# A change to a kernel

A Trainium2 kernel in raw Bass. Each change is traced through the code before it is run; then its result is given, and at the end why.

## The inputs

From the reference program:

~~~python
D_MODEL = 2048
BATCH = 1
SEQ = 256
DEPTH = 1
HEAD_DIM = 128
MIX_WIDTH = D_MODEL
A_WIDTH = MIX_WIDTH // 2
B_WIDTH = MIX_WIDTH - A_WIDTH
A_HEADS = A_WIDTH // HEAD_DIM
B_SUB_DIM = HEAD_DIM // 2
B_HEADS = B_WIDTH // (2 * B_SUB_DIM)
B_VDIM = 2 * B_SUB_DIM
IN_WIDTH = 3 * A_WIDTH + 3 * B_WIDTH
D_FF = 5632
ROPE_THETA = 500000.0
ROPE_FRACTION = 4
DILATED_PATTERNS = ((128, 1), (512, 4), (2048, 16))
Q_BLOCK = 128
EPS = 1e-6
kernel_name = "hybrid_dilated_diff_macaron_block"
_drawn_inputs = setup_inputs
def setup_inputs(seed: int = 0) -> dict:
    key = jax.random.key(seed)
    ks = jax.random.split(key, 20)
    f32 = jnp.float32
    def nrm(k, shape, scale):
        return jax.random.normal(k, shape, f32) * scale
    def gain(k, shape):
        return 1.0 + 0.02 * jax.random.normal(k, shape, f32)
    return {
        "x": jax.random.normal(ks[0], (BATCH, SEQ, D_MODEL), f32),
        "ffn1_norm": gain(ks[1], (DEPTH, D_MODEL)),
        "ffn1_w_in": nrm(ks[2], (DEPTH, D_MODEL, 2 * D_FF), D_MODEL ** -0.5),
        "ffn1_w_out": nrm(ks[3], (DEPTH, D_FF, D_MODEL), D_FF ** -0.5),
        "mix_norm": gain(ks[4], (DEPTH, D_MODEL)),
        "w_in": nrm(ks[5], (DEPTH, D_MODEL, IN_WIDTH), D_MODEL ** -0.5),
        "a_q_norm": gain(ks[6], (DEPTH, HEAD_DIM)),
        "a_k_norm": gain(ks[7], (DEPTH, HEAD_DIM)),
        "b_q_norm": gain(ks[8], (DEPTH, B_SUB_DIM)),
        "b_k_norm": gain(ks[9], (DEPTH, B_SUB_DIM)),
        "lambda_q1": nrm(ks[10], (DEPTH, B_SUB_DIM), 0.1),
        "lambda_k1": nrm(ks[11], (DEPTH, B_SUB_DIM), 0.1),
        "lambda_q2": nrm(ks[12], (DEPTH, B_SUB_DIM), 0.1),
        "lambda_k2": nrm(ks[13], (DEPTH, B_SUB_DIM), 0.1),
        "a_out_norm": gain(ks[14], (DEPTH, HEAD_DIM)),
        "b_out_norm": gain(ks[15], (DEPTH, B_VDIM)),
        "w_out": nrm(ks[16], (DEPTH, MIX_WIDTH, D_MODEL), MIX_WIDTH ** -0.5),
        "ffn2_norm": gain(ks[17], (DEPTH, D_MODEL)),
        "ffn2_w_in": nrm(ks[18], (DEPTH, D_MODEL, 2 * D_FF), D_MODEL ** -0.5),
        "ffn2_w_out": nrm(ks[19], (DEPTH, D_FF, D_MODEL), D_FF ** -0.5),
    }
def setup_inputs(seed=0):
    import zlib
    import numpy as np
    out = dict(_drawn_inputs(seed))
    spreads = {}
    factors = {'ffn1_norm': 4.724,
     'a_q_norm': 5.378,
     'a_k_norm': 5.477,
     'b_q_norm': 6.316,
     'b_k_norm': 5.483,
     'lambda_q1': 200.0,
     'a_out_norm': 99.676,
     'b_out_norm': 123.568,
     'ffn2_norm': 26.12,
     'lambda_q2': 59.568,
     'lambda_k2': 26.12}
    for name, (base, spread) in spreads.items():
        noise = np.random.default_rng([zlib.crc32(name.encode()), seed]).standard_normal(out[name].shape)
        drawn = base * np.exp(spread * noise) if base else spread * noise
        out[name] = __import__('jax').numpy.asarray(drawn.astype(out[name].dtype))
    for name, factor in factors.items():
        out[name] = (out[name] * factor).astype(out[name].dtype)
    return out
~~~

## The kernel

This version passes the check below. Parts that the changes do not touch are left out, as marked.

~~~python
from contextlib import ExitStack
import numpy as np
import concourse.bass as bass
from concourse import mybir
ALU = mybir.AluOpType
ACT = mybir.ActivationFunctionType
F32 = mybir.dt.float32
F32R = mybir.dt.float32r
I32 = mybir.dt.int32
AX_X = mybir.AxisListType.X
P = 128
SEQ = 256
# ... lines 13 to 17 left out
NC = 512
KT = 4
# ... lines 20 to 31 left out
UK = 2
PARTS_D = [KT] * (KD // KT)
UNITS_D = 2 * len(PARTS_D)
FFN_ITERS = FF // NC
# ... lines 36 to 38 left out
KS = 4
K_PLAIN = KD - 2 * KS
IN_LOOPS = FFN_ITERS - 1
IN_PAIRS = IN_LOOPS // 2
# ... lines 43 to 53 stand in the diff
B_HEADS = B_GROUPS * HEADS_C
SEG = 3 * len(PARTS_D)
S_BLOCKS = (2, 5, 8, 10)
ENDS = (7, 9)
# ... lines 58 to 62 left out
LONG_RAW = ((0, 0, 0), (0, 2, 0), (2, 0, 0), (TSLOT, 0, 1), (2, 2, 0), (1, 2, 0), (TSLOT, 0, 3), (1, 0, 2), (3, 0, 0),
            (3, 2, 0), (2, 0, 0), (0, 2, 4), (2, 2, 0), (3, 0, 0), (3, 2, 0))
SHORT_RAW = LONG_RAW[:X3] + ((3, 0, 0), (TSLOT, 0, 4), (3, 2, 0))
PERIODS = ((0, 0, (3, 4)), (0, 1, (6, 7)), (0, 2, (9, 10)), (1, 0, (0, 1)), (1, 1, (3,)), (1, 2, (4,)), (1, 3, (6,)))
N_LONG = 4
OUT_ENDS = OUT_FIRST + N_LONG * LONG + (len(PERIODS) - N_LONG) * SHORT
# ... lines 69 to 75 stand in the diff
    return OUT_FIRST + LONG * min(m, N_LONG) + SHORT * max(m - N_LONG, 0)
def out_source(v):
    if v < OUT_FIRST:
        return v // 2, v % 2 * UK, 1, 0
# ... lines 80 to 82 left out
    m = max(m for m in range(len(PERIODS)) if period_at(m) <= v)
    w = v - period_at(m)
    slot, k0, made = (LONG_RAW if m < N_LONG else SHORT_RAW)[w]
    late = m < N_LONG and w >= X5
    return slot, k0, 2 + m + (0 if slot < 2 else min(m, N_LONG) + late), made and 4 * m + made
PROJ_ORDER = [(c, j) for j in range(3) for c in (0, 1)] + [(2, 0), (2, 1), (2, 2), (0, 3), (1, 3), (2, 3)] + [(3, j) for j in range(4)]
PROJ_BANK = (0, 1, 2, 1)
LANDED = np.cumsum([[0] * RAW, [2 + IN_LOOPS] * RAW, OUT_LANDED, [GROUPS * SEG // RAW] * RAW, [len(PARTS_D)] * RAW,
                    [2 + IN_LOOPS] * RAW, OUT_LANDED], axis=0).tolist()
UNITS_IN = IN_FIRST + IN_LOOPS * IN_UNITS
UNIT = np.cumsum([0, UNITS_IN, OUT_UNITS, 2 * GROUPS * SEG, 8 * len(PARTS_D), UNITS_IN, OUT_UNITS]).tolist()
READS = np.cumsum([[0, 0, 0], [FFN_ITERS, 0, 0], [2, 2, 0], [6, 6, 0], [1, 2, 1], [FFN_ITERS, 0, 0], [2, 2, 0]], axis=0).tolist()
IN1, OUT1, QKV, PROJ, IN2, OUT2 = range(6)
# ... lines 96 to 118 left out
def hybrid_layer_kernel(nc, x, ffn1_norm, ffn1_w_in, ffn1_w_out, mix_norm, w_in, a_q_norm, a_k_norm, b_q_norm,
# ... lines 120 to 125 left out
    with ExitStack() as ctx:
        def sb(name, shape, dt=F32, stack=ctx):
            return stack.enter_context(nc.sbuf_tensor(name, shape, dt))
        def sem(name):
            return ctx.enter_context(nc.semaphore(name))
        cst = sb("cst", [P, P + N_ROPE])
        x_sb = sb("x_sb", [P, TT, D])
        rows = sb("rows", [P, 2, TT, NC])
# ... lines 134 to 153 left out
        with ExitStack() as sums:
            b_11 = sb("b_11", [P, KS, NC], F32, sums)
            s_hi = sb("s_hi", [P, 4, KS, P], F32R, sums)
            b_21 = sb("b_21", [P, KS, NC], F32, sums)
            b_22 = sb("b_22", [P, KS, NC], F32, sums)
            b_12 = sb("b_12", [P, KS, NC], F32, sums)
            t_1 = sb("t_1", [P, KS, NC], F32, sums)
            act_raw = sb("act_raw", [P, IN_LOOPS * KT, SEQ], F32, sums)
        s_raw = t_1[:, :, :].rearrange("p k (f s) -> p f k s", s=P)
        t_raw = rows[:, 0, :, :]
        s_out_raw = rows[:, 1, :, :].rearrange("p t (f k s) -> p (t f) k s", k=UK, s=P)
        s_out_rows = rows[:, 1, :, :].rearrange("p t (f s) -> p (t f) s", s=UK * P)
# ... lines 166 to 193 left out
        acc = [ctx.enter_context(nc.psum_tensor(f"acc{i}", [P, TT, NC], F32)) for i in range(2)]
        turn = [ctx.enter_context(nc.psum_tensor(f"turn{i}", [P, TT * NC], F32)) for i in range(2)]
# ... lines 196 to 200 left out
        partial = [turn[1][:, i * NC:(i + 1) * NC] for i in range(2)]
        product = {1: partial[0], 5: partial[1], 6: turn[0][:, 0:NC], 7: turn[0][:, NC:2 * NC]}
        banks = acc + [turn[1][:, :].rearrange("p (t n) -> p t n", n=NC)]
        ident = cst[:, 0:P]
        at = P
        rope = []
        for half in (16, 8):
# ... lines 208 to 232 left out
        lo_ready = sem("lo_ready")
        units_used = sem("units_used")
# ... lines 235 to 244 left out
        act_hi_ready = sem("act_hi_ready")
        act_ready = sem("act_ready")
        s_raw_ready = sem("s_raw_ready")
# ... lines 248 to 253 stand in the diff
        u_added = sem("u_added")
        x_added = sem("x_added")
        up_ready = sem("up_ready")
# ... lines 257 to 288 left out
        def in_raw(piece):
            if piece < B11:
                return w_raw[:, piece, :, :]
            return {B11: b_11, B12: b_12, B21: b_21, B22: b_22, T1: t_1}[piece][:, :, :]
        def paired(i, half):
            return lambda per, first=0: i * (2 * per) + (half * per + first)
# ... lines 295 to 305 left out
        def _(sp):
            def load(src, col, k0, count, slot, freed=None):
                if freed is not None:
                    sp.wait_ge(lo_ready, freed)
                sp.dma_start(w_raw[:, slot % RAW, 0:count, :],
# ... lines 311 to 317 left out
            def load_in(src, s_in, i, first=False, pieces=tuple(FREED)):
                base = UNIT[s_in] + IN_FIRST
                for piece in pieces:
                    if not first:
                        sp.wait_ge(lo_ready, i * IN_UNITS + (base + FREED[piece]))
                    elif piece < B11:
                        sp.wait_ge(lo_ready, UNIT[s_in] + 2 * (piece + len(PARTS_D) + 1))
                    elif s_in == IN2:
                        sp.wait_ge(units_used, UNIT[s_in])
                    up = piece in (U0, U1, B12, B22)
                    col = (0 if first else i * NC) + ((1 if first else 2) * NC + up * FF)
                    if piece in (B11, B12, B21, B22):
                        k0 = K_PLAIN + (KS if piece in (B21, B22) else 0)
                        sp.dma_start(in_raw(piece), src[:, k0:k0 + KS, bass.ds(col, NC)]
                                     ).then_inc(block_landed[piece - B11], 16)
                    else:
                        load(src, col, piece % 2 * KT, KT, piece)
            def ffn(w1, w2, s_in, s_out, gain):
                gate_up = tiled(w1)
                if s_in == IN2:
                    load_first(gate_up, s_in)
                    load_in(gate_up, s_in, 0, True)
                with sp.Fori(0, IN_LOOPS - 1) as i:
                    load_in(gate_up, s_in, i)
                down = tiled(w2)
                for slot in range(RAW):
                    load(down, slot // 2 * NC, slot % 2 * KT, KT, slot, UNIT[s_out] - IN_UNITS + FREED[slot])
                for m, (p, g, js) in enumerate(PERIODS[:N_LONG]):
# ... lines 346 to 353 left out
                if gain is not None:
                    sp.wait_ge(act_ready, ROUNDS)
                    sp.wait_ge(s_raw_ready, S_GROUPS)
                    sp.dma_start(gain_row[:, :], gain.to_broadcast([P, D])).then_inc(gain_landed, 16)
                a, b = 2 * NC, 3 * NC
                prev = UNIT[s_out] + period_at(N_LONG - 1)
                j, k = S_BLOCKS[PERIODS[N_LONG][1]] * KT, PERIODS[N_LONG][2][0] * KT
# ... lines 361 to 364 left out
                for m in range(N_LONG, len(PERIODS)):
                    at = UNIT[s_out] + period_at(m)
                    n = 0 if s_out == OUT1 else 1
# ... lines 368 to 374 stand in the diff
            gate_up1 = tiled(ffn1_w_in)
            half = NC // 2
            sp.dma_start(x_sb[:, :, 0:half], x_dram[:, :, 0:half]).then_inc(x_half_landed, 16)
            sp.dma_start(w_raw[:, 0, 0:UK, :], gate_up1[:, 0:UK, 0:NC]).then_inc(w_half_landed[0], 16)
            sp.dma_start(x_sb[:, :, half:NC], x_dram[:, :, half:NC]).then_inc(x_landed[0], 16)
            sp.dma_start(w_raw[:, 0, UK:KT, :], gate_up1[:, UK:KT, 0:NC]).then_inc(raw_landed[0], 16)
            for c in range(1, 4):
                cols = slice(c * NC, (c + 1) * NC)
                sp.dma_start(x_sb[:, :, cols], x_dram[:, :, cols]).then_inc(x_landed[c], 16)
                if c == 1:
                    sp.dma_start(w_raw[:, 1, 0:UK, :], gate_up1[:, KT:KT + UK, 0:NC]).then_inc(w_half_landed[1], 16)
                    sp.dma_start(w_raw[:, 1, UK:KT, :], gate_up1[:, KT + UK:2 * KT, 0:NC]).then_inc(raw_landed[1], 16)
                else:
                    load(gate_up1, 0, KT * c, KT, c)
            load_first(gate_up1, IN1, RAW, RAW + 2)
            load_in(gate_up1, IN1, 0, True, (B11, B12))
            load_first(gate_up1, IN1, RAW + 2, RAW + 3)
            load_in(gate_up1, IN1, 0, True, (B22, B21))
            load_first(gate_up1, IN1, RAW + 3)
            load_in(gate_up1, IN1, 0, True, (G0,))
            sp.dma_start(cst[:, P:P + N_ROPE], consts[:, P + TT * SEQ:N_CONST]).then_inc(const_landed, 16)
            for gain, dst in ((a_q_norm, g_aq), (a_k_norm, g_ak), (a_out_norm, g_ao), (b_out_norm, g_bo),
                              (b_q_norm, g_bq), (b_k_norm, g_bk)):
                sp.dma_start(dst, gain.to_broadcast([P, gain.shape[1]])).then_inc(const_landed, 16)
            for n, gain in enumerate((a_q_norm, a_k_norm)):
                sp.dma_start(gain_col[:, n:n + 1], gain.rearrange("o d -> d o")).then_inc(const_landed, 16)
            for n, gain in enumerate((b_q_norm, b_k_norm)):
                for c in range(2):
                    sp.dma_start(gain_col[SUB * c:SUB * (c + 1), TT + n:TT + n + 1],
                                 gain.rearrange("o d -> d o")).then_inc(const_landed, 16)
            for n, vec in enumerate((lambda_q1, lambda_k1, lambda_q2, lambda_k2)):
                sp.dma_start(lam_in[:, n, :], vec.to_broadcast([P, SUB])).then_inc(const_landed, 16)
            load_in(gate_up1, IN1, 0, True, (G1, U0, U1))
            ffn(ffn1_w_in, ffn1_w_out, IN1, OUT1, mix_norm)
            qkv_w = tiled(w_in)
            for g in range(GROUPS):
# ... lines 411 to 417 left out
                if g == 0:
                    sp.wait_ge(units_used, UNIT[QKV])
                    sp.dma_start(mask[:, :, :], consts[:, P:P + TT * SEQ]
                                 .rearrange("p (t s) -> p t s", t=TT)).then_inc(mask_landed, 16)
            sp.wait_ge(rows_ready, ROWS[R_MIX] - UNREADY)
            sp.dma_start(gain_row[:, :], ffn2_norm.to_broadcast([P, D])).then_inc(gain_landed, 16)
# ... lines 424 to 426 left out
            ffn(ffn2_w_in, ffn2_w_out, IN2, OUT2, None)
            for c in range(3):
                wait_read(sp, OUT2, c)
                sp.dma_start(out_dram[:, :, c * NC:(c + 1) * NC],
                             x_sb[:, :, c * NC:(c + 1) * NC]).then_inc(stored, 16)
            for t in range(TT):
                sp.wait_ge(last_rows, t + 1)
                sp.dma_start(out_dram[:, t, 3 * NC:4 * NC], x_sb[:, t, 3 * NC:4 * NC]).then_inc(stored, 16)
            sp.wait_ge(stored, 80)
        @block.tensor
        def _(pe):
            def unit(u, k0, count, lhs, bank, first, last, halves=False):
                pe.wait_ge(lo_ready, u + 1)
                slot = u % RING
                for kk in range(count):
                    for t in range(TT):
                        hi, lo = (a[:, k0 + kk, t * P:(t + 1) * P] for a in lhs)
                        o = banks[bank][:, t, :]
# ... lines 445 to 450 left out
                mm.then_inc(units_used, 1)
# ... lines 452 to 460 left out
            def turn_rows(r, buf, split, pair=None, copied=None):
# ... lines 462 to 467 left out
                for k in range(4):
                    for t in range(TT):
                        mm = nc.tensor.transpose(turn4[pair][:, k, t * P:(t + 1) * P],
                                                 rows[:, buf, t, k * P:(k + 1) * P], ident)
# ... lines 472 to 484 left out
            def in_unit(s_in, u0, half, v, k0, bank, begun, stop):
                pe.wait_ge(lo_ready, u0 + v + 1)
                slot = (UNIT[s_in] + IN_FIRST + half * IN_UNITS + v) % RING
                for kk in range(UK):
                    for t in range(TT):
                        hi, lo = (a[:, k0 + kk, t * P:(t + 1) * P] for a in h)
                        o = banks[bank][:, t, :]
# ... lines 492 to 494 left out
                mm.then_inc(units_used, 1)
            def form(s_in, u0, half, p, lhs, o, start, stop):
                for v in (p, p + 1):
                    pe.wait_ge(lo_ready, u0 + v + 1)
                    slot = (UNIT[s_in] + IN_FIRST + half * IN_UNITS + v) % RING
                    for kk in range(UK):
                        at = UK * (v - p) + kk
                        hi, lo = (a[:, at, :] for a in lhs)
                        nc.tensor.matmul(o, hi, w_hi[:, slot, kk, :], start=start and at == 0, stop=False)
                        nc.tensor.matmul(o, hi, w_lo[:, slot, kk, :], start=False, stop=False)
                        mm = nc.tensor.matmul(o, lo, w_hi[:, slot, kk, :], start=False, stop=stop and at == KS - 1)
                    mm.then_inc(units_used, 1)
            def block_of(half, t):
                k0 = K_PLAIN + half * KS
                return tuple(a[:, k0:k0 + KS, t * P:(t + 1) * P] for a in h)
# ... lines 510 to 518 left out
            def early_unit(v, split, count):
# ... lines 520 to 523 left out
                pe.wait_ge(lo_ready, v + 1)
                early_pass(v, w_lo, h_hi, range(UK)).then_inc(units_used, 1)
            def first_unit():
# ... lines 527 to 537 left out
                pe.wait_ge(lo_ready, 1)
                early_pass(0, w_lo, h_hi, range(1, UK)).then_inc(units_used, 1)
            def hidden_first(s_in, r0):
                u0 = UNIT[s_in]
                bank_wait(s_in, 0, 0)
                if s_in == IN1:
# ... lines 544 to 560 left out
            def hidden(s_in, i, half, r0, n):
                at = paired(i, half)
                u0 = at(IN_UNITS, UNIT[s_in] + IN_FIRST)
                bank_wait(s_in, 0, at(1, 1))
                for v in range(P1):
# ... lines 566 to 568 left out
                if s_in == IN2:
                    pe.wait_ge(bank_free[2], READS[s_in][2])
                form(s_in, u0, half, P1, block_of(0, 0), partial[0], True, True)
                form(s_in, u0, half, P5, sum_of(1), partial[1], True, True)
                in_unit(s_in, u0, half, UP0, 0, 1, False, False)
                form(s_in, u0, half, P2, block_of(1, 0), banks[0][:, 0, :], False, True)
                in_unit(s_in, u0, half, UP1, UK, 1, True, False)
# ... lines 576 to 584 stand in the diff
                pe.wait_ge(lo_ready, u + 1)
                slot = u % RING
                for kk in range(UK):
                    hi, lo = (a[:, kk, :] for a in lhs)
# ... lines 589 to 591 left out
                mm.then_inc(units_used, 1)
# ... lines 593 to 597 left out
            def period(s_out, n, m):
                p, g, js = PERIODS[m]
                u0 = UNIT[s_out] + period_at(m)
                j = S_BLOCKS[g]
                begin, end = g == 0, m in (N_LONG - 2, len(PERIODS) - 1)
# ... lines 603 to 608 left out
                if m == 0:
                    pe.wait_ge(partial_added, IN_LOOPS * (n + 1))
# ... lines 611 to 615 left out
                out_form(u0 + Q2, out_block(j, 1, 0), banks[0][:, 0, :], opens, False)
# ... lines 617 to 627 left out
                out_form(u0 + Q3, out_sum(g, 4), banks[1][:, 0, :], opens, False)
# ... lines 629 to 632 left out
                if m >= N_LONG:
                    plain(X3, js[0], 0, 1)
                    out_form(u0 + SHORT_Q4, out_block(j, 1, 1), banks[0][:, 1, :], False, False)
# ... lines 636 to 642 left out
                out_form(u0 + Q4, out_block(j, 1, 1), banks[0][:, 1, :], False, closes)
# ... lines 644 to 646 left out
            def down(s_out, r0, n, turns):
# ... lines 648 to 656 left out
                for m in range(len(PERIODS)):
# ... lines 658 to 665 left out
            def ffn(s_in, s_out, r0, n, final):
                hidden_first(s_in, r0)
                with pe.Fori(0, IN_PAIRS) as i:
# ... lines 669 to 713 left out
            def attention_step(s):
# ... lines 715 to 727 left out
                if turned_at(s):
# ... lines 729 to 731 left out
                    for k in range(4):
                        for t in range(TT):
                            mm = nc.tensor.transpose(turn4[0][:, k, t * P:(t + 1) * P],
                                                     rows[:, g % 2, t, k * P:(k + 1) * P], ident)
                    mm.then_inc(rows_turned, 1)
            def project(n):
# ... lines 738 to 742 left out
                elif v == 0:
# ... lines 744 to 758 left out
            ffn(IN1, OUT1, ROWS[R_FFN1], 0, False)
# ... lines 760 to 779 left out
            ffn(IN2, OUT2, ROWS[R_FFN2], 1, True)
        @block.scalar
        def _(act):
            def split_hi(stage, first, last, parts):
                for v in range(first, last):
# ... lines 785 to 788 left out
                    if u >= RING:
                        act.wait_ge(units_used, u - RING + 1)
# ... lines 791 to 793 left out
            def split_in_hi(s_in, i, half, n, first, last):
                at = paired(i, half)
                for v in range(first, last):
# ... lines 797 to 803 stand in the diff
                        act.wait_ge(block_landed[piece - B11], at(16, (IN_LOOPS * n + 1) * 16))
                    act.wait_ge(units_used, at(IN_UNITS, UNIT[s_in] + IN_FIRST + v - RING + 1))
                    slot = (UNIT[s_in] + IN_FIRST + half * IN_UNITS + v) % RING
                    nc.scalar.activation(w_hi[:, slot, :, :], in_raw(piece)[:, k0:k0 + UK, :],
                                         ACT.Copy).then_inc(hi_ready, 1)
            def split_out_hi(s_out, n, first, last):
                for v in range(first, last):
# ... lines 811 to 817 stand in the diff
                    src = t_raw if slot == TSLOT else w_raw[:, slot, k0:k0 + UK, :]
                    nc.scalar.activation(w_hi[:, u % RING, :, :], src, ACT.Copy).then_inc(hi_ready, 1)
            def turn_split_hi(r, dst, k, pair):
# ... lines 821 to 837 left out
            def copy_partial(s_in, at):
                act.wait_ge(units_used, at(IN_UNITS, UNIT[s_in] + IN_FIRST + P1 + 2))
                nc.scalar.activation(rows[:, 0, 0, :], partial[0], ACT.Copy).then_inc(partial_copied, 1)
# ... lines 841 to 843 left out
            def round_act(j):
                src = act_raw[:, KT * j:KT * (j + 1), :] if j < IN_LOOPS else act_last
# ... lines 846 to 849 left out
            def round_in_sums(n):
                act.wait_ge(s_raw_ready, S_GROUPS * n + 1)
                nc.scalar.activation(s_hi[:, :, :, :], s_raw, ACT.Copy).then_inc(s_hi_ready, 1)
            def round_sums(n, g):
                act.wait_ge(s_raw_ready, S_GROUPS * n + 2 + g)
                nc.scalar.activation(h_hi[:, 4 * g:4 * g + 4, :], s_out_rows, ACT.Copy).then_inc(s_hi_ready, 1)
            def copy_m1(s_out, n, p, m):
# ... lines 857 to 863 stand in the diff
                act.wait_ge(bank_free[0], at(1, READS[s_in][0] + 2))
                for t in range(TT):
                    s = nc.scalar.activation(rows[:, 0, t, :], rows[:, 0, t, :], ACT.Silu, scale=rstd[:, t:t + 1])
                s.then_inc(gated, 1)
            def hidden(s_in, i, half, r0, n, ending=False):
                at = paired(i, half)
# ... lines 870 to 881 left out
            def ffn(s_in, s_out, r0, n, updated, final):
# ... lines 883 to 904 left out
                act.wait_ge(units_used, UNIT[s_in] + UNITS_D)
                for t in range(TT):
                    s = nc.scalar.activation(rows[:, 0, t, :], acc[0][:, t, :], ACT.Silu, scale=rstd[:, t:t + 1])
# ... lines 908 to 912 left out
                with act.Fori(0, IN_PAIRS - 1) as i:
                    for half in range(2):
                        hidden(s_in, i, half, r0, n)
                for half in range(2):
                    hidden(s_in, IN_PAIRS - 1, half, r0, n, half == 1)
# ... lines 918 to 971 left out
            def copy_chunk(q):
                g, kind = divmod(q, 3)
                act.wait_ge(units_used, UNIT[QKV] + UNITS_D * (q + 1))
# ... lines 975 to 1077 left out
            ffn(IN1, OUT1, ROWS[R_FFN1], 0, lambda: act.wait_ge(x_landed[3], 16), False)
# ... lines 1079 to 1109 left out
            ffn(IN2, OUT2, ROWS[R_FFN2], 1, lambda: wait_read(act, PROJ, 3), True)
        @block.vector
        def _(dve):
            chain = [0]
            def link(ins):
                chain[0] += 1
                ins.then_inc(dve_chain, 1)
                dve.wait_ge(dve_chain, chain[0])
            def split_lo(stage, first, last, parts):
                for v in range(first, last):
# ... lines 1120 to 1123 left out
                    nc.vector.tensor_tensor(w_lo[:, slot, 0:count, :], w_raw[:, v // 2 % RAW, k0:k0 + count, :],
                                            w_hi[:, slot, 0:count, :].bitcast(F32),
                                            ALU.subtract).then_inc(lo_ready, 1)
            def split_in_lo(s_in, i, half, first, last):
                at = paired(i, half)
                for v in range(first, last):
                    piece, k0 = IN_RAW[v % IN_UNITS]
                    slot = (UNIT[s_in] + IN_FIRST + half * IN_UNITS + v) % RING
                    dve.wait_ge(hi_ready, at(IN_UNITS, UNIT[s_in] + IN_FIRST + v + 1))
                    nc.vector.tensor_tensor(w_lo[:, slot, :, :], in_raw(piece)[:, k0:k0 + UK, :],
                                            w_hi[:, slot, :, :].bitcast(F32), ALU.subtract).then_inc(lo_ready, 1)
            def split_out_lo(s_out, first, last):
                for v in range(first, last):
# ... lines 1137 to 1140 left out
                    nc.vector.tensor_tensor(w_lo[:, u % RING, :, :], src, w_hi[:, u % RING, :, :].bitcast(F32),
                                            ALU.subtract).then_inc(lo_ready, 1)
            def weight_sum(o, a, b, op):
                nc.vector.tensor_tensor(o, a, b, op).then_inc(sum_ready, 1)
            def turn_split_lo(r, dst_hi, dst_lo, k, pair):
                dve.wait_ge(turn_hi, r + 1)
                nc.vector.tensor_tensor(dst_lo[:, bass.ds(k, 4), :], turn4[pair],
                                        dst_hi[:, bass.ds(k, 4), :].bitcast(F32),
                                        ALU.subtract).then_inc(turn_split, 1)
            def scale_lo(c, ks, done):
                for k in ks:
                    at = 4 * c + k
                    s = nc.vector.scalar_tensor_tensor(h_lo[:, at, :], turn4[xg_at[c]][:, k, :], norm_col[:, at:at + 1],
                                                       h_hi[:, at, :].bitcast(F32), ALU.mult, ALU.subtract)
# ... lines 1155 to 1158 left out
            def inverse_root(y, src, width, done=None, count=0):
                n = y.shape[1]
                mean, square, bits = root[:, 0:n], root[:, 16:16 + n], root[:, 32:32 + n].bitcast(I32)
                link(nc.vector.tensor_scalar(mean, src, 1.0 / width, EPS, ALU.mult, ALU.add))
                link(nc.vector.tensor_scalar(bits, mean.bitcast(I32), 1, None, ALU.arith_shift_right))
                link(nc.vector.tensor_scalar(y.bitcast(I32), bits, -1, ROOT_MAGIC, ALU.mult, ALU.add))
                for step in range(3):
                    link(nc.vector.tensor_tensor(square, y, y, ALU.mult))
                    link(nc.vector.scalar_tensor_tensor(square, square, -0.5, mean, ALU.mult, ALU.mult))
                    last = nc.vector.scalar_tensor_tensor(y, square, 1.5, y, ALU.add, ALU.mult)
                    if step < 2 or done is None:
                        link(last)
# ... lines 1171 to 1173 left out
            def norm_factor(n):
                dve.wait_ge(x_squared, 8 * (n + 1))
                link(nc.vector.tensor_reduce(rstd[:, :], sumsq[:, :, :], AX_X, ALU.add))
                inverse_root(rstd[:, :], rstd[:, :], D, rstd_ready, n + 1)
                if n != 1:
                    link(nc.vector.tensor_scalar(half_rstd[:, :], rstd[:, :], 0.5, None, ALU.mult))
            def gain_x(r, c, turned):
# ... lines 1181 to 1183 left out
                nc.vector.tensor_tensor(rows[:, xg_at[c], :, :], x_sb[:, :, cols],
                                        gain_row[:, cols].unsqueeze(1).to_broadcast([P, TT, NC]),
                                        ALU.mult).then_inc(rows_ready, 1)
            def add(o, psum, other):
                return nc.vector.tensor_tensor(o, psum, other, ALU.add)
            def round_act(n, j):
# ... lines 1190 to 1193 left out
                src = act_raw[:, k, :] if j < IN_LOOPS else act_last
                nc.vector.tensor_tensor(act_lo[:, k, :], src, act_hi[:, k, :].bitcast(F32),
                                        ALU.subtract).then_inc(act_ready, 1)
            def hidden(s_in, i, half, n, ending=False):
                at = paired(i, half)
                u0 = UNIT[s_in] + IN_FIRST
                sums, copies, done = SUMS * n, 3 * IN_LOOPS * n, IN_LOOPS * n + 1
# ... lines 1201 to 1232 stand in the diff
                if ending:
                    round_act(n, 1)
                split_in_lo(s_in, i, half, 24, 26)
                dve.wait_ge(units_used, at(IN_UNITS, u0 + IN_UNITS))
                add(rows[:, 1, :, :], acc[1][:, :, :], rows[:, 1, :, :]).then_inc(up_ready, 1)
                dve.wait_ge(up_ready, at(1, done))
                dve.wait_ge(gated, at(1, done))
                nc.vector.tensor_tensor(rows[:, 0, :, :], rows[:, 0, :, :], rows[:, 1, :, :],
                                        ALU.mult).then_inc(rows_ready, 1)
            def activation_wide(first, last):
                wide = rows[:, :, :, :].rearrange("p b t n -> p (b t n)").rearrange("p (k s) -> p k s", s=SEQ)
                to, k = slice(KS * first, KS * last), slice(K_PLAIN + KS * first, K_PLAIN + KS * last)
# ... lines 1245 to 1250 stand in the diff
                link(nc.vector.tensor_tensor(raw[:, 1], raw[:, 0], a_11, ALU.subtract))
                nc.vector.tensor_tensor(raw[:, 3], a_12, raw[:, 1], ALU.subtract).then_inc(s_raw_ready, 1)
            def out_sums(n, g):
# ... lines 1254 to 1258 left out
                src = act_raw[:, k0:k0 + KT, :] if S_BLOCKS[g] < IN_LOOPS else act_last
                activation_sums(s_out_raw, *(src[:, UK * half:UK * (half + 1), t * P:(t + 1) * P]
                                             for half in range(2) for t in range(TT)))
            def split_out_sums(n, g):
                dve.wait_ge(s_hi_ready, S_GROUPS * n + 2 + g)
                k = slice(4 * g, 4 * g + 4)
                nc.vector.tensor_tensor(h_lo[:, k, :], s_out_rows, h_hi[:, k, :].bitcast(F32),
                                        ALU.subtract).then_inc(s_ready, 1)
            def split_sums(n):
                dve.wait_ge(s_hi_ready, S_GROUPS * n + 1)
                nc.vector.tensor_tensor(s_lo[:, :, :, :], s_raw, s_hi[:, :, :, :].bitcast(F32),
                                        ALU.subtract).then_inc(s_ready, 1)
            def update_x(stage, c, units):
                dve.wait_ge(units_used, UNIT[stage] + units)
                bank = place(stage, c)[0]
                for t in range(TT):
                    o = x_sb[:, t, c * NC:(c + 1) * NC]
                    by = 1.0 if stage == PROJ else half_rstd[:, t:t + 1]
                    s = nc.vector.scalar_tensor_tensor(o, banks[bank][:, t, :], by, o, ALU.mult, ALU.add)
                s.then_inc(bank_free[bank], 1)
                wait_read(dve, stage, c)
            def ffn(s_in, s_out, r0, n, final):
                if n == 0:
# ... lines 1282 to 1284 left out
                    dve.wait_ge(turn_split, 3)
                    activation_wide(0, 1)
                    split_lo(s_in, 7, 8, PARTS_D)
# ... lines 1288 to 1294 stand in the diff
                    split_sums(n)
                    split_lo(s_in, 16, 20, PARTS_D)
                    lambda_sums()
                else:
                    split_lo(s_in, 4, 8, PARTS_D)
                    turn_split_lo(r0 - 1, h_hi, h_lo, 12, 0)
                    norm_factor(2 * n)
# ... lines 1302 to 1308 stand in the diff
                dve.wait_ge(bank_free[0], READS[s_in][0] + 1)
                dve.wait_ge(units_used, UNIT[s_in] + 2 * UNITS_D)
                nc.vector.tensor_tensor(rows[:, 0, :, :], acc[1][:, :, :], rows[:, 0, :, :], ALU.mult).then_inc(rows_ready, 1)
                with dve.Fori(0, IN_PAIRS - 1) as i:
                    for half in range(2):
                        hidden(s_in, i, half, n)
                for half in range(2):
                    hidden(s_in, IN_PAIRS - 1, half, n, half == 1)
                down(s_out, r0, n, final)
            def last_update(stage, c):
                bank = place(stage, c)[0]
                for t in range(TT):
                    if t == 0:
                        dve.wait_ge(first_half, 1)
                    else:
                        dve.wait_ge(units_used, UNIT[stage] + OUT_UNITS)
                    o = x_sb[:, t, c * NC:(c + 1) * NC]
                    nc.vector.scalar_tensor_tensor(o, banks[bank][:, t, :], half_rstd[:, t:t + 1], o,
# ... lines 1327 to 1333 stand in the diff
                dve.wait_ge(raw_landed[1], 16 * (LANDED[s_out][1] + 2 + m))
                if m > N_LONG:
                    dve.wait_ge(lo_ready, at - SHORT + SHORT_Q4 + 1)
                weight_sum(t_raw, b_12, b_11, ALU.subtract)
# ... lines 1338 to 1343 left out
                dve.wait_ge(sum_ready, made + 1)
                weight_sum(b_12, b_22, b_12, ALU.subtract)
                dve.wait_ge(lo_ready, at + Q5 + 1)
                weight_sum(t_raw, b_22, t_raw, ALU.subtract)
                split_out_lo(s_out, u0 + Q3, u0 + X3)
                dve.wait_ge(sum_ready, made + 3)
            def long_period(s_out, n, m, x1, x5, x6, x7, x8):
                u0, at = period_at(m), UNIT[s_out] + period_at(m)
                b_21 = w_raw[:, 0, UK:KT, :]
                begin_products(s_out, n, m, x1)
                dve.wait_ge(lo_ready, at + Q2 + 1)
                weight_sum(b_21, b_21, t_raw, ALU.subtract)
# ... lines 1356 to 1364 left out
            def short_period(s_out, n, m):
                u0, at = period_at(m), UNIT[s_out] + period_at(m)
                begin_products(s_out, n, m, nothing)
                dve.wait_ge(lo_ready, at + Q6 + 1)
                weight_sum(t_raw, w_raw[:, 0, UK:KT, :], t_raw, ALU.subtract)
# ... lines 1370 to 1372 left out
            def down(s_out, r0, n, final):
                r = r0 + FFN_ITERS
                done = 8 * n
                def add_m6(p, m):
                    u0 = UNIT[s_out] + period_at(m)
                    dve.wait_ge(m1_copied, 2 * n + p + 1)
                    dve.wait_ge(units_used, u0 + Q6 + 1)
                    add(rows[:, p, 1, :], product[6], rows[:, p, 0, :]).then_inc(u_added, 1)
                    dve.wait_ge(u_added, done + 4 * p + 1)
                    if p:
                        dve.wait_ge(lo_ready, u0 + SHORT_Q4 + 1)
                    add(rows[:, 1 - p, 0, :], product[5], rows[:, p, 1, :]).then_inc(u_added, 1)
                def add_m7(p, m):
                    dve.wait_ge(units_used, UNIT[s_out] + period_at(m) + Q7 + 1)
                    add(rows[:, p, 1, :], product[7], rows[:, p, 1, :]).then_inc(u_added, 1)
                    dve.wait_ge(u_added, done + 4 * p + 2)
                    add(rows[:, 1 - p, 1, :], product[7], rows[:, 1 - p, 0, :]).then_inc(u_added, 1)
                def add_rows(p):
                    dve.wait_ge(u_added, done + 4 * (p + 1))
                    for t in range(TT):
                        if p:
                            for c in range(2):
                                o = x_sb[:, t, (2 + c) * NC:(3 + c) * NC]
                                s = nc.vector.scalar_tensor_tensor(o, rows[:, 1 - c, t, :], half_rstd[:, t:t + 1], o,
                                                                   ALU.mult, ALU.add)
                        else:
                            o = x_sb[:, t, 0:2 * NC].rearrange("p (c n) -> p c n", n=NC)
                            s = nc.vector.scalar_tensor_tensor(o, rows[:, :, t, :], half_rstd[:, t:t + 1], o, ALU.mult, ALU.add)
# ... lines 1401 to 1454 left out
            def lambda_sums():
# ... lines 1456 to 1458 left out
                nc.vector.tensor_reduce(lam[:, 0:2], lam_prod[:, :, :], AX_X, ALU.add).then_inc(lam_sums, 1)
# ... lines 1460 to 1464 left out
            def scale_qk(m):
# ... lines 1466 to 1470 left out
                nc.vector.tensor_reduce(ss.rearrange("p (t h) -> p t h", t=TT),
                                        squares[:, :, :].rearrange("p t (h d) -> p t h d", d=width),
                                        AX_X, ALU.add).then_inc(qk_summed, 1)
# ... lines 1474 to 1480 left out
            def maxima(u):
# ... lines 1482 to 1490 left out
                else:
                    link(nc.vector.tensor_reduce(row_max[:, :], score.rearrange("p c t s -> p (c t) s"), AX_X, ALU.max))
                    nc.vector.tensor_scalar(neg_max[:, :], row_max[:, :], -SCALE_B, None,
                                            ALU.mult).then_inc(max_ready, 1)
            def finish_weights(u):
# ... lines 1496 to 1502 left out
                link(nc.vector.reciprocal(inv, row_sum[:, :]))
                link(nc.vector.tensor_scalar(neg_lam_inv[:, :], inv[:, TT:2 * TT], lam[:, 1:2], None, ALU.mult))
                for t in range(TT):
                    s = nc.vector.tensor_scalar(masked[:, t, :], probs[:, 1, t, :], neg_lam_inv[:, t:t + 1], None, ALU.mult)
                link(s)
                if u:
                    dve.wait_ge(w_turned, u)
                for t in range(TT):
                    s = nc.vector.scalar_tensor_tensor(weights[:, t, :], probs[:, 0, t, :], inv[:, t:t + 1],
                                                       masked[:, t, :], ALU.mult, ALU.add)
                s.then_inc(weights_ready, 1)
            def norm_heads(g, first=0, last=HEADS_C):
                dve.wait_ge(head_copied, HEADS_C * g + last)
                inverse_root(head_rstd[:, TT * first:TT * last], head_ss[:, TT * first:TT * last], HD)
                for n in range(first, last):
                    for t in range(TT):
                        o = rows[:, g % 2, t, n * HD:(n + 1) * HD]
# ... lines 1520 to 1546 left out
            nc.vector.tensor_tensor(w_lo[:, 0, 0, :], w_raw[:, 0, 0, :], w_hi[:, 0, 0, :].bitcast(F32),
                                    ALU.subtract).then_inc(first_split, 1)
            dve.wait_ge(hi_ready, 1)
            nc.vector.tensor_tensor(w_lo[:, 0, 1, :], w_raw[:, 0, 1, :], w_hi[:, 0, 1, :].bitcast(F32),
                                    ALU.subtract).then_inc(lo_ready, 1)
            dve.wait_ge(turn_hi, 1)
            scale_lo(0, range(2, 4), turn_split)
            split_lo(IN1, 1, 2, PARTS_D)
            dve.wait_ge(c1_half_hi, 1)
            scale_lo(1, range(2), c1_half_split)
            split_lo(IN1, 2, 4, PARTS_D)
            dve.wait_ge(turn_hi, 2)
            scale_lo(1, range(2, 4), turn_split)
            split_lo(IN1, 4, 5, PARTS_D)
            scale_norm(2)
            ffn(IN1, OUT1, ROWS[R_FFN1], 0, False)
# ... lines 1563 to 1600 left out
            ffn(IN2, OUT2, ROWS[R_FFN2], 1, True)
        @block.gpsimd
        def _(pool):
            chain = [0]
            def link(ins):
# ... lines 1606 to 1611 stand in the diff
            pool.wait_ge(ident_ready, 1)
            pool.wait_ge(const_landed, 16 * 17)
            nc.gpsimd.memset(gain_col[0:HD // 4, 0:2], 1.0).then_inc(col_ready, 1)
# ... lines 1615 to 1620 stand in the diff
                for kind, gain in enumerate(norms):
                    g_1, g_2 = (gain[:, half * n:half * (n + 1)].unsqueeze(1).to_broadcast([P, TT, half]) for n in range(2))
                    for n, (f, g) in enumerate(((cos, g_1), (sin, g_2), (cos, g_2), (sin, g_1))):
                        s = nc.gpsimd.tensor_tensor(turns[:, kind, n, :, :], f, g, ALU.mult)
            link(s)
            for m in range(2 * GROUPS):
# ... lines 1627 to 1635 left out
                temps = [rot[:, n, :].rearrange("p (t h r) -> p t h r", t=TT, h=heads) for n in range(4)]
                for n, v in enumerate((x1, x2, x2, x1)):
                    f = turns[:, kind, n, :, :].unsqueeze(2).to_broadcast([P, TT, heads, half])
                    s = nc.gpsimd.tensor_tensor(temps[n], v, f, ALU.mult)
# ... lines 1640 to 1645 stand in the diff
def kernel(**inputs):
    import concourse.bacc as bacc
    from concourse.bass_utils import run_bass_kernel_spmd
    nc = bacc.Bacc("TRN2", target_bir_lowering=False, num_devices=1, dynamic_dma_scratch_size=1024)
# ... lines 1650 to 1657 left out
~~~

## The check

Each version is built for the chip and then run in the instruction-level simulator with its race detector on. The run must end, and the outputs must be finite and agree with the reference within bounds. A version can fail by a data race, a semaphore race, a deadlock, NaN or inf, wrong values, a read of memory that it has not written, or a refusal by the build. The simulator fills memory that was never written with NaN and refuses most reads of bytes that still belong to an earlier tile.

## Change 1, to the kernel above

~~~diff
--- before.py
+++ after.py
@@ -43,11 +43,12 @@
 IN_FIRST = 16
 G0, G1, U0, U1, B11, B12, B21, B22, T1 = range(9)
 IN_RAW = ((G0, 0), (G0, 2), (G1, 0), (G1, 2), (B11, 0), (B11, 2), (T1, 0), (T1, 2), (U0, 0), (B21, 0), (B21, 2),
-          (U0, 2), (T1, 0), (T1, 2), (B22, 0), (B22, 2), (B21, 0), (B21, 2), (B12, 0), (B12, 2), (U1, 0), (U1, 2))
+          (U0, 2), (T1, 0), (T1, 2), (B22, 0), (B22, 2), (B12, 0), (B12, 2), (B21, 0), (B21, 2), (U1, 0), (U1, 2))
 IN_UNITS = len(IN_RAW)
-P1, P5, UP0, P2, UP1, P6, P3, P4, P7, UP2 = 4, 6, 8, 9, 11, 12, 14, 16, 18, 20
-SUM_OF = {P5: 1, P5 + 1: 1, P6: 3, P6 + 1: 3, P4: 4, P4 + 1: 4, P7: 2, P7 + 1: 2}
-FREED = {G0: 2, G1: 4, B11: 6, U0: 12, B22: 16, B21: 18, B12: 20, U1: 22}
+P1, P5, UP0, P2, UP1, P6, P3, P7, P4, UP2 = 4, 6, 8, 9, 11, 12, 14, 16, 18, 20
+SUM_OF = {P5: 1, P5 + 1: 1, P6: 3, P6 + 1: 3, P7: 2, P7 + 1: 2}
+IN_SUMS = 3
+FREED = {G0: 2, G1: 4, B11: 6, U0: 12, B22: 16, B12: 18, B21: 20, U1: 22}
 assert 2 * IN_UNITS % RING == 0 and K_PLAIN == 2 * KT and IN_LOOPS == 2 * IN_PAIRS and KS == KT
 B_GROUPS = 2
 HEADS = GROUPS * HEADS_C
@@ -69,7 +70,7 @@
 OUT_UNITS = OUT_ENDS + 8
 END_SLOTS = (2, 0, 1, 3)
 OUT_LANDED = [2 + len(PERIODS)] * 2 + [2 + len(PERIODS) + N_LONG] * 2
-SUMS = 4 * IN_LOOPS + 4 * len(PERIODS)
+SUMS = IN_SUMS * IN_LOOPS + 4 * len(PERIODS)
 ROUNDS = FFN_ITERS
 S_GROUPS = 1 + len(S_BLOCKS)
 def period_at(m):
@@ -248,6 +249,7 @@
         s_hi_ready = sem("s_hi_ready")
         s_ready = sem("s_ready")
         sum_ready = sem("sum_ready")
+        full_sum_landed = sem("full_sum_landed")
         partial_copied = sem("partial_copied")
         partial_added = sem("partial_added")
         m1_copied = sem("m1_copied")
@@ -368,7 +370,7 @@
                     ending = m == len(PERIODS) - 1
                     j, k = (ENDS[1] * KT, ENDS[0] * KT) if ending else (S_BLOCKS[PERIODS[m + 1][1]] * KT, PERIODS[m + 1][2][0] * KT)
                     load(down, a, k, KT, 2, at + X2 + 1)
-                    sp.wait_ge(sum_ready, SUMS * n + 4 * (IN_LOOPS + m + 1))
+                    sp.wait_ge(sum_ready, SUMS * n + IN_SUMS * IN_LOOPS + 4 * (m + 1))
                     load(down, a, j, KT, 0)
                     load(down, b, k if ending else j, KT, 1, at + Q7 + 1)
                     load(down, b, j if ending else k, KT, 3, at + SHORT_X4 + 1)
@@ -576,9 +578,9 @@
                 pe.wait_ge(partial_copied, at(3, 3 * IN_LOOPS * n + 1))
                 form(s_in, u0, half, P6, sum_of(2), partial[0], True, True)
                 form(s_in, u0, half, P3, sum_of(4), banks[1][:, 0, :], False, False)
-                form(s_in, u0, half, P4, block_of(1, 1), banks[0][:, 1, :], False, True)
                 pe.wait_ge(partial_copied, at(3, 3 * IN_LOOPS * n + 2))
                 form(s_in, u0, half, P7, sum_of(3), partial[0], True, True)
+                form(s_in, u0, half, P4, block_of(1, 1), banks[0][:, 1, :], False, True)
                 for v in range(UP2, IN_UNITS):
                     in_unit(s_in, u0, half, v, UK * (v - UP2 + 2), 1, True, v == IN_UNITS - 1)
             def out_form(u, lhs, o, start, stop):
@@ -797,7 +799,9 @@
                     later, w = divmod(v, IN_UNITS)
                     piece, k0 = IN_RAW[w]
                     if w in SUM_OF:
-                        act.wait_ge(sum_ready, at(4, SUMS * n + SUM_OF[w]))
+                        act.wait_ge(sum_ready, at(IN_SUMS, SUMS * n + SUM_OF[w] + IN_SUMS * later))
+                    elif w in (P4, P4 + 1):
+                        act.wait_ge(full_sum_landed, at(16, 16 * (IN_LOOPS * n + 1 + later)))
                     elif piece < B11:
                         act.wait_ge(raw_landed[piece], at(16, (LANDED[s_in][piece] + later + 3) * 16))
                     else:
@@ -811,7 +815,7 @@
                     u = UNIT[s_out] + v
                     slot, k0, landed, made = out_source(v)
                     if made:
-                        act.wait_ge(sum_ready, SUMS * n + 4 * IN_LOOPS + made)
+                        act.wait_ge(sum_ready, SUMS * n + IN_SUMS * IN_LOOPS + made)
                     else:
                         act.wait_ge(raw_landed[slot], (LANDED[s_out][slot] + landed) * 16)
                     act.wait_ge(units_used, u - RING + 1)
@@ -857,7 +861,7 @@
                 if p:
                     act.wait_ge(s_ready, S_GROUPS * (n + 1))
                 else:
-                    act.wait_ge(sum_ready, SUMS * n + 4 * (IN_LOOPS + m + 1))
+                    act.wait_ge(sum_ready, SUMS * n + IN_SUMS * IN_LOOPS + 4 * (m + 1))
                 act.wait_ge(units_used, UNIT[s_out] + period_at(m) + Q1 + 1)
                 nc.scalar.activation(rows[:, p, 0, :], product[1], ACT.Copy).then_inc(m1_copied, 1)
             def silu(s_in, at):
@@ -1201,32 +1205,30 @@
                 landed = at(16, (IN_LOOPS * n + 1) * 16)
                 dve.wait_ge(block_landed[B11 - B11], landed)
                 dve.wait_ge(block_landed[B12 - B11], landed)
-                weight_sum(t_1[:, :, :], b_12[:, :, :], b_11[:, :, :], ALU.subtract)
+                weight_sum(t_1[:, :, :], b_12[:, :, :], b_11[:, :, :], ALU.add)
                 split_in_lo(s_in, i, half, 4, 5)
                 dve.wait_ge(block_landed[B22 - B11], landed)
-                dve.wait_ge(sum_ready, at(4, sums + 1))
-                weight_sum(b_12[:, :, :], b_22[:, :, :], b_12[:, :, :], ALU.subtract)
+                dve.wait_ge(sum_ready, at(IN_SUMS, sums + 1))
+                weight_sum(b_12[:, :, :], b_22[:, :, :], b_12[:, :, :], ALU.add)
                 split_in_lo(s_in, i, half, 5, 9)
                 dve.wait_ge(lo_ready, at(IN_UNITS, u0 + P5 + 2))
-                weight_sum(t_1[:, :, :], b_22[:, :, :], t_1[:, :, :], ALU.subtract)
-                split_in_lo(s_in, i, half, 9, 14)
-                dve.wait_ge(sum_ready, at(4, sums + 3))
-                dve.wait_ge(lo_ready, at(IN_UNITS, u0 + P2 + 2))
-                weight_sum(b_21[:, :, :], b_21[:, :, :], t_1[:, :, :], ALU.subtract)
-                split_in_lo(s_in, i, half, 14, 18)
+                weight_sum(t_1[:, :, :], b_22[:, :, :], t_1[:, :, :], ALU.add)
+                split_in_lo(s_in, i, half, 9, 17)
                 dve.wait_ge(units_used, at(IN_UNITS, u0 + P6 + 2))
                 dve.wait_ge(partial_copied, at(3, copies + 1))
                 add(rows[:, 1, 0, :], partial[0], rows[:, 0, 0, :]).then_inc(partial_copied, 1)
-                split_in_lo(s_in, i, half, 18, 22)
+                split_in_lo(s_in, i, half, 17, 21)
                 dve.wait_ge(units_used, at(IN_UNITS, u0 + P7 + 2))
                 dve.wait_ge(partial_copied, at(3, copies + 2))
                 add(rows[:, 0, 1, :], partial[0], rows[:, 1, 0, :]).then_inc(partial_copied, 1)
-                add(rows[:, 1, 0, :], partial[1], rows[:, 1, 0, :])
+                nc.vector.tensor_tensor(rows[:, 1, 0, :], partial[1], rows[:, 1, 0, :], ALU.subtract)
                 dve.wait_ge(partial_copied, at(3, copies + 3))
-                add(rows[:, 1, 1, :], partial[1], rows[:, 0, 1, :]).then_inc(partial_added, 1)
+                nc.vector.tensor_tensor(rows[:, 1, 1, :], partial[1], rows[:, 0, 1, :],
+                                        ALU.subtract).then_inc(partial_added, 1)
                 if ending:
                     round_act(n, 0)
-                split_in_lo(s_in, i, half, 22, 23)
+                split_in_lo(s_in, i, half, 21, 23)
+                dve.wait_ge(units_used, at(IN_UNITS, u0 + P4 + 2))
                 dve.wait_ge(partial_added, at(1, done))
                 add(rows[:, 0, :, :], acc[0][:, :, :], rows[:, 0, :, :]).then_inc(bank_free[0], 1)
                 split_in_lo(s_in, i, half, 23, 24)
@@ -1245,6 +1247,11 @@
                 link(nc.vector.tensor_tensor(wide[:, to, :], h_hi[:, k, :].bitcast(F32), h_lo[:, k, :].bitcast(F32),
                                              ALU.add))
                 return [wide[:, KS * half:KS * (half + 1), t * P:(t + 1) * P] for half in range(2) for t in range(TT)]
+            def signed_sums(raw, a_11, a_21, a_12, a_22):
+                link(nc.vector.tensor_tensor(raw[:, 0], a_21, a_22, ALU.subtract))
+                nc.vector.tensor_tensor(raw[:, 2], a_11, a_21, ALU.subtract)
+                link(nc.vector.tensor_tensor(raw[:, 1], raw[:, 0], a_11, ALU.subtract))
+                nc.vector.tensor_tensor(raw[:, 3], a_12, raw[:, 1], ALU.add).then_inc(s_raw_ready, 1)
             def activation_sums(raw, a_11, a_21, a_12, a_22):
                 link(nc.vector.tensor_tensor(raw[:, 0], a_22, a_21, ALU.add))
                 nc.vector.tensor_tensor(raw[:, 2], a_11, a_21, ALU.subtract)
@@ -1288,7 +1295,7 @@
                     dve.wait_ge(turn_split, 4)
                     blocks = activation_wide(1, 2)
                     split_lo(s_in, 8, 10, PARTS_D)
-                    activation_sums(s_raw, *blocks)
+                    signed_sums(s_raw, *blocks)
                     split_lo(s_in, 10, 11, PARTS_D)
                     norm_factor(2 * n)
                     split_lo(s_in, 11, 16, PARTS_D)
@@ -1302,7 +1309,7 @@
                     split_lo(s_in, 8, 10, PARTS_D)
                     blocks = activation_wide(0, 2)
                     split_lo(s_in, 10, 11, PARTS_D)
-                    activation_sums(s_raw, *blocks)
+                    signed_sums(s_raw, *blocks)
                     split_lo(s_in, 11, 12, PARTS_D)
                     split_sums(n)
                     split_lo(s_in, 12, 20, PARTS_D)
@@ -1327,7 +1334,7 @@
                                                    ALU.mult, ALU.add).then_inc(last_rows, 1)
             def begin_products(s_out, n, m, x1):
                 u0, at = period_at(m), UNIT[s_out] + period_at(m)
-                made = SUMS * n + 4 * (IN_LOOPS + m)
+                made = SUMS * n + IN_SUMS * IN_LOOPS + 4 * m
                 b_11, b_12, b_22 = w_raw[:, 0, 0:UK, :], w_raw[:, 1, 0:UK, :], w_raw[:, 1, UK:KT, :]
                 split_out_lo(s_out, u0 + Q1, u0 + Q2)
                 dve.wait_ge(raw_landed[0], 16 * (LANDED[s_out][0] + 2 + m))
@@ -1606,6 +1613,11 @@
                 chain[0] += 1
                 ins.then_inc(pool_chain, 1)
                 pool.wait_ge(pool_chain, chain[0])
+            def full_sums(s_in, n):
+                for i in range(IN_LOOPS):
+                    pool.wait_ge(lo_ready, UNIT[s_in] + IN_FIRST + IN_UNITS * i + P2 + 2)
+                    pool.wait_ge(sum_ready, SUMS * n + IN_SUMS * i + 3)
+                    nc.gpsimd.dma_start(b_21[:, :, :], t_1[:, :, :], accum_op=ALU.add).then_inc(full_sum_landed, 16)
             nc.gpsimd.memset(ident, 1.0).then_inc(ones_set, 1)
             pool.wait_ge(ones_set, 1)
             nc.gpsimd.affine_select(ident, ident, [[-1, P]], ALU.is_equal, 0.0, 0, 1).then_inc(ident_ready, 1)
@@ -1615,6 +1627,7 @@
             for c in range(2):
                 nc.gpsimd.memset(gain_col[SUB * c:SUB * c + SUB // 4, 2:4], 1.0).then_inc(col_ready, 1)
             pool.wait_ge(col_ready, 3)
+            full_sums(IN1, 0)
             pool.wait_ge(units_used, UNIT[QKV])
             for turns, (cos, sin), norms in ((turns_a, rope[0], (g_aq, g_ak)), (turns_b, rope[1], (g_bq, g_bk))):
                 half = turns.shape[4]
@@ -1640,6 +1653,7 @@
                 link(s)
                 nc.gpsimd.tensor_tensor(x1, temps[0], temps[1], ALU.subtract)
                 nc.gpsimd.tensor_tensor(x2, temps[2], temps[3], ALU.add).then_inc(qk_normed, 1)
+            full_sums(IN2, 1)
 _INS = ["x", "ffn1_norm", "ffn1_w_in", "ffn1_w_out", "mix_norm", "w_in", "a_q_norm", "a_k_norm", "b_q_norm",
         "b_k_norm", "lambda_q1", "lambda_k1", "lambda_q2", "lambda_k2", "a_out_norm", "b_out_norm", "w_out",
         "ffn2_norm", "ffn2_w_in", "ffn2_w_out"]
~~~

### Trace

1. Hunks in order.
   - Constants: the last pieces of `IN_RAW` swap, so P7 is 16 (B12) and P4 is 18 (B21); `SUM_OF` drops P4, `IN_SUMS = 3`, and `FREED` gets B12 18 and B21 20.
   - `SUMS`: 3 per hidden loop plus 4 per period.
   - New semaphore `full_sum_landed`.
   - SP: `sum_ready` threshold.
   - PE: P7 ahead of P4.
   - ACT: waits in `split_in_hi`, `split_out_hi`, `copy_m1`.
   - DVE `hidden`: weight sums become additions, the `b_21` sum goes, split ranges shift, two adds become subtracts, and a `units_used` wait appears.
   - DVE: `signed_sums` added and called twice; `begin_products` count.
   - Pool: `full_sums`, an accumulating DMA `t_1` into `b_21`, called for IN1 and IN2.

2. Does the algebra hold? `signed_sums` gives s0 = a21-a22, s2 = a11-a21, s1 = a21-a22-a11, s3 = a12+a21-a22-a11. The weights are T1 = b11+b12, T3 = b12+b22, T2 = b11+b12+b22, and F = T2+b21. The products are m1 = a11b11, m2 = a12b21, m3 = s3·b22, m4 = a22·F, m5 = s0·T1, m6 = s1·T2, m7 = s2·T3. These are Winograd's with inner row 1 and output column 1 negated. That yields c11 = m1+m2, c12 = m5-(m1+m6)+m3, c21 = m1+m6+m7+m4, c22 = m5-(m1+m6+m7).

3. The code against that. `rows[:, 1, 0]` = m6+m1, then `rows[:, 0, 1]` = m7 + that, then `rows[:, 1, 0]` = `partial[1]` minus itself = m5-m1-m6, and `rows[:, 1, 1]` = m5-u3. Bank 0 adds m2 (t=0) and m4 (t=1); bank 1 adds m3 to t=0. The block order from `activation_wide` (half outer, t inner) is a11, a21, a12, a22, which matches the parameters. As an expansion check on c21, the b12 coefficient is a21-a22-a11 + a11-a21 + a22 = 0, and the b21 coefficient is a22. The signs agree.

4. Sum counts. The loop makes three sums: T1 (1), T3 (2), T2 (3). ACT waits `at(IN_SUMS, SUMS * n + SUM_OF[w] + ...)`: loop 0, n=0 needs 1 for P5, 3 for P6, 2 for P7; with IN_LOOPS = 10 the last loop needs 30 for P6. OUT then starts at 30, where `made = SUMS * n + IN_SUMS * IN_LOOPS + 4 * m`. `split_out_hi`, `copy_m1` and the SP wait use the same base. SUMS = 30+28 = 58, so n=1 begins at 58. Other waits in left-out period lines are not printed.

5. Is `b_21` ready for the DMA? The pool waits `lo_ready` at base+22i+11 (P2+2 = 11). Units 9 and 10 have then been read by DVE for lo, and each lo waits `hi_ready`, so ACT has read them too. It also waits `sum_ready` at SUMS·n+3i+3, that is, T2 written. Trips: i=0 wants 11 and 3; i=5 wants 121 and 18; i=9 wants 209 and 30. The original raw data landed before unit 9's hi. Both reads and writes precede the DMA.

6. Who reads the result? ACT units 18 and 19 wait `full_sum_landed` at 16·(10n+loop+1), which are 16, 96, 160 for loops 0, 5, 9 with n=0. DVE's lo for 18 follows that hi. Can two of these DMAs overlap and share the count, the hazard the Trainium skill's DMA page warns of? DMA i+1 needs sum 3(i+1)+1, issued by DVE only after lo 18 of loop i, which needs hi 18, which needs all 16·(i+1). So only one is in flight, and the full count means that all data landed.

7. Could the next loop overwrite `t_1` while the DMA still reads it? DVE's `weight_sum(t_1, ...)` comes after its lo of units 18 and 19, hence after landing. Could SP reload `b_21` early? `FREED[B21]` = 20 requires lo of unit 19. `b_12` is released at 18, after lo of 17, and T3 was summed long before. `b_22` at 16 also follows both its sums and its two units. At IN2 the first load waits on `units_used`, later than every IN1 accumulation.

8. DVE T2 overwrites `t_1` after `lo_ready` base+8, so both halves of T1 are split. T3 overwrites `b_12` after sum 1. The removed `sum_ready` sums+3 wait protected the removed DVE sum; the split of unit 12 is covered through ACT's wait for 3.

9. PE and PSUM. P6 fills `partial[0]`; DVE adds after `units_used` base+14 and bumps `partial_copied`; PE waits for copy 2 before P7 overwrites that bank. P7 ends at 18, which DVE waits for before reading. P4 now finishes later, at unit 19, while DVE reads `acc[0]` for the gate. Is that read too early? The new `units_used` wait at P4+2 = 20 precedes it. `banks[1]` keeps P3 before UP2 with the stop on the last unit. P4's `start=False` still extends the group opened by the gate units.

10. Is there a wait cycle? DVE splits 9 to 16, adds P6, splits 17 to 20, adds P7, splits 21 and 22, then waits for P4. P6 needs lo 13; P7 needs lo 17 and copy 2; P4 needs lo 19. All come earlier on DVE. The DMA needs only lo 10 and sum 3, also earlier than hi 18. The value of RING and ACT's call order are in left-out lines; with RING 4, hi 20 needs unit 16 used and hi 22 needs unit 18 used, both available at that point.

11. In-place `rows[:, 1, 0]` reads a value counted by `partial_copied` copies+2, which DVE already waited for. `rows[:, 1, 1]` waits copies+3. In `signed_sums` every dependent pair has a `link`: raw 0 before raw 1, raw 1 before raw 3. Raw 2 is finished ahead of the linked raw 1 on the in-order Vector queue, and the last write increments `s_raw_ready`.

12. Pool placement. `full_sums(IN1, 0)` stands before the wait for UNIT[QKV], so the rope products only start later than IN1, when they already had to. The IN2 call follows all the `qk_normed` work. Constants are loaded before `ffn`, so `const_landed` is met before the loops begin.

13. Is the operand legal? The DMA page makes accumulation SWDGE-only, and this is issued from GpSimd, fp32 on both sides without a cast. The destination names every element once: 2048 per partition, which meets the stated CCE maximum of 2048. `dynamic_dma_scratch_size=1024` is small; for a plain copy, eight pairs plus a completion per engine are 9 descriptors of 16 B, 144 B per ring if rows stay whole. The Trainium skill does not say how the builder sizes an accumulating DMA, so this stays a small residual.

14. Weighing. The riskiest new access is the DMA's read-modify-write of `b_21`, between its raw use in P2 and its summed use in P4. It is closed by the pool's `lo_ready` wait at P2+2 and ACT's `full_sum_landed` wait. The signs, counts and bank order agree too. The forecast is a pass, with some doubt over the left-out lines and the scratch size.

Verdict before the run: it passes the check (chance of passing: 80 in 100).

### Result

The version passed the check. It also gave the right result on a Trainium2 chip.

## Why change 1 passed

A near version failed with a data race:

~~~text
PsumBankConflict: PSUM bank conflict (core 0): DVE READ(acc0) and the earlier PE WRITE(acc0) both use PSUM bank 1, partitions 0-31, and nothing orders them: the earlier instruction is PE instruction #411 and engine DVE is only synchronized with PE instructions through #405.
Prior Instruction I-1144 :  PE Matmult out=[dt.float32@acc0_set+512:[[1024, 128], [1, 512]]] in=[dt.float32r@w_hi_set+3584:[[4096, 128], [1, 512]], dt.float32r@h_lo_set+3968:[[4096, 128], [1, 128]]] start_tensor_calc=False stop_tensor_calc=True tile_size=(128, 128) tile_position=(0, 0)  update:S[units_used]++1
[cut]
~~~

From that version to this one:

~~~diff
--- before.py
+++ after.py
@@ -1229,4 +1229,5 @@
                     round_act(n, 0)
                 split_in_lo(s_in, i, half, 21, 23)
+                dve.wait_ge(units_used, at(IN_UNITS, u0 + P4 + 2))
                 dve.wait_ge(partial_added, at(1, done))
                 add(rows[:, 0, :, :], acc[0][:, :, :], rows[:, 0, :, :]).then_inc(bank_free[0], 1)
@@ -1614,11 +1615,8 @@
                 pool.wait_ge(pool_chain, chain[0])
             def full_sums(s_in, n):
-                with pool.Fori(0, IN_PAIRS) as i:
-                    for half in range(2):
-                        at = paired(i, half)
-                        pool.wait_ge(lo_ready, at(IN_UNITS, UNIT[s_in] + IN_FIRST + P2 + 2))
-                        pool.wait_ge(sum_ready, at(IN_SUMS, SUMS * n + 3))
-                        nc.gpsimd.dma_start(b_21[:, :, :], t_1[:, :, :],
-                                            accum_op=ALU.add).then_inc(full_sum_landed, 16)
+                for i in range(IN_LOOPS):
+                    pool.wait_ge(lo_ready, UNIT[s_in] + IN_FIRST + IN_UNITS * i + P2 + 2)
+                    pool.wait_ge(sum_ready, SUMS * n + IN_SUMS * i + 3)
+                    nc.gpsimd.dma_start(b_21[:, :, :], t_1[:, :, :], accum_op=ALU.add).then_inc(full_sum_landed, 16)
             nc.gpsimd.memset(ident, 1.0).then_inc(ones_set, 1)
             pool.wait_ge(ones_set, 1)
~~~

The easiest place to break was the gate bank. P4 moved from units 16 and 17 to 18 and 19, behind P7, and it still writes `banks[0][:, 1, :]`, which is `acc[0]`, t=1.

Before the change, DVE's `units_used` wait at `u0 + P7 + 2` (count 20) followed P4, so it also covered `add(rows[:, 0, :, :], acc[0][:, :, :], ...)`. With P7 = 16 that wait reaches only 18. The added `dve.wait_ge(units_used, at(IN_UNITS, u0 + P4 + 2))` asks for 20 and restores the order.

The near version lacks this wait, and its message fits. The other hunk only unrolls Pool's loop with the same wait counts and does not touch `acc[0]`. The PE write at `acc0_set+512` is t=1; `h_lo_set+3968` is 15*256+128, the last row of `block_of(1, 1)`; `stop_tensor_calc=True` marks P4's last matmul, in unit 19. DVE was synchronized through #405, six matmuls (one unit) before #411. That is unit 18, reached because the hi split of unit 22 waits for it. The deciding rule is in the message and the PSUM page: two engines may not touch one bank and quadrant unordered.

The accumulating DMA is closed by `lo_ready` at `P2 + 2`, `sum_ready` and `full_sum_landed`. The chip run also gave right results.

The trace in hindsight. The forecast was right. Step 9 decided it: it asked whether `acc[0]` is read too early and closed that with the wait at 20, the line the near version lacked. Step 10 left RING to left-out lines and assumed 4; the message's partition step of 4096 elements (4*2*512) supports 4. Step 13 left open whether `dynamic_dma_scratch_size=1024` suffices; the build and the chip run settle that for this DMA. Step 14 named the DMA as riskiest, whereas the near run failed at the bank that step 9 had covered. Step 4 left some period waits unprinted; the pass settles them for this check.

To carry over. When products are reordered on TensorE, check for each PSUM bank that the reader's `units_used` count still covers the last unit writing that bank, since a wait for another product may have covered it only by its place in the old order.
